# Warm-up matmuls on the Tensor engine, and an earlier, per-tile transposed-x column group at the layer boundary

A Trainium2 kernel in raw Bass, reviewed for correctness before it was run.

## The reference

~~~python
import math
import jax, jax.numpy as jnp
from jax import lax
import numpy as np
D_MODEL = 2048
BATCH = 1
SEQ = 256
DEPTH = 2
EXPAND = 2
W_MIX = EXPAND * D_MODEL
W_CONV = W_MIX // 2
CONV_GROUPS = 16
CONV_WIDTH = 3
N_RET_HEADS = 8
W_RET = W_MIX - W_CONV
RET_DV = W_RET // N_RET_HEADS
RET_DK = RET_DV // 2
W_QK = N_RET_HEADS * RET_DK
RET_CHUNK = 128
ROPE_THETA = 10000.0
NORM_EPS = 1e-6
W_IN_SPLITS = (W_CONV, W_CONV, W_CONV, W_CONV, W_QK, W_QK, W_RET, W_RET)
W_IN_TOTAL = sum(W_IN_SPLITS)
kernel_name = "hybrid_shortconv_retention_parallel_heads"
def _rmsnorm(x, gain):
    xf = x.astype(jnp.float32)
    y = xf * lax.rsqrt(jnp.mean(xf * xf, axis=-1, keepdims=True) + NORM_EPS)
    return (y * gain.astype(jnp.float32)).astype(x.dtype)
def _rope(t, positions):
    half = t.shape[-1] // 2
    inv_freq = ROPE_THETA ** (-jnp.arange(half, dtype=jnp.float32) / half)
    ang = positions.astype(jnp.float32)[..., None] * inv_freq
    cos, sin = jnp.cos(ang)[:, :, None, :], jnp.sin(ang)[:, :, None, :]
    tf = t.astype(jnp.float32)
    t1, t2 = tf[..., :half], tf[..., half:]
    return jnp.concatenate([t1 * cos - t2 * sin, t1 * sin + t2 * cos], axis=-1)
def _causal_short_conv(u, w):
    s = u.shape[1]
    up = jnp.pad(u, ((0, 0), (CONV_WIDTH - 1, 0), (0, 0)))
    return sum(w[k] * up[:, k:k + s] for k in range(CONV_WIDTH))
def _retention_chunkwise(q, k, v):
    b, s, h, dk = q.shape
    dv = v.shape[-1]
    n = s // RET_CHUNK
    log_gamma = jnp.log(1.0 - 2.0 ** (-5.0 - jnp.arange(h, dtype=jnp.float32)))
    idx = jnp.arange(RET_CHUNK, dtype=jnp.float32)
    diff = idx[:, None] - idx[None, :]
    decay_in = jnp.where(diff[None] >= 0,
                         jnp.exp(jnp.maximum(diff, 0.0)[None] * log_gamma[:, None, None]), 0.0)
    zeta = jnp.exp((RET_CHUNK - 1 - idx)[:, None] * log_gamma[None])
    xi = jnp.exp((idx + 1.0)[:, None] * log_gamma[None])
    gamma_chunk = jnp.exp(RET_CHUNK * log_gamma)
    qc = q.reshape(b, n, RET_CHUNK, h, dk)
    kc = k.reshape(b, n, RET_CHUNK, h, dk)
    vc = v.reshape(b, n, RET_CHUNK, h, dv)
    scores = jnp.einsum('bnihd,bnjhd->bnhij', qc, kc) * decay_in[None, None]
    inner = jnp.einsum('bnhij,bnjhe->bnihe', scores, vc)
    kv = jnp.einsum('bnjhd,bnjhe->bnhde', kc * zeta[None, None, :, :, None], vc)
    def step(state, kv_i):
        return gamma_chunk[None, :, None, None] * state + kv_i, state
    _, states_prev = lax.scan(step, jnp.zeros((b, h, dk, dv), jnp.float32), jnp.moveaxis(kv, 1, 0))
    states_prev = jnp.moveaxis(states_prev, 0, 1)
    cross = jnp.einsum('bnihd,bnhde->bnihe', qc, states_prev) * xi[None, None, :, :, None]
    return (inner + cross).reshape(b, s, h, dv)
def _head_groupnorm(y, gain):
    mu = jnp.mean(y, axis=-1, keepdims=True)
    var = jnp.mean(jnp.square(y - mu), axis=-1, keepdims=True)
    yn = (y - mu) * lax.rsqrt(var + NORM_EPS)
    return yn.reshape(y.shape[0], y.shape[1], -1) * gain.astype(jnp.float32)
def _mixer_layer(x, c, positions, norm_pre, norm_post, w_ada, b_ada, w_in, conv_w, gn_gain, w_out):
    b, s, _ = x.shape
    mod = jax.nn.silu(c) @ w_ada + b_ada
    shift, scale, gate = jnp.split(mod, 3, axis=-1)
    h = _rmsnorm(x, norm_pre) * (1.0 + scale[:, None, :]) + shift[:, None, :]
    z = h @ w_in
    offs = list(np.cumsum(W_IN_SPLITS)[:-1])
    gb, gcin, u, g_c, q, k, v, g_r = jnp.split(z, offs, axis=-1)
    y_conv = gb * _causal_short_conv(gcin * u, conv_w)
    y_conv = y_conv * jax.nn.silu(g_c)
    q = _rope(q.reshape(b, s, N_RET_HEADS, RET_DK), positions)
    k = _rope(k.reshape(b, s, N_RET_HEADS, RET_DK), positions) * (RET_DK ** -0.5)
    v = v.reshape(b, s, N_RET_HEADS, RET_DV).astype(jnp.float32)
    ret = _head_groupnorm(_retention_chunkwise(q, k, v), gn_gain).astype(x.dtype)
    y_ret = ret * jax.nn.silu(g_r)
    o = jnp.concatenate([y_conv, y_ret], axis=-1) @ w_out
    return x + gate[:, None, :] * _rmsnorm(o, norm_post)
def setup_inputs(seed: int = 0) -> dict:
    key = jax.random.key(seed)
    ks = jax.random.split(key, 12)
    f32 = jnp.float32
    x = jax.random.normal(ks[0], (BATCH, SEQ, D_MODEL), f32)
    c = jax.random.normal(ks[1], (BATCH, D_MODEL), f32)
    offset = jax.random.randint(ks[2], (BATCH, 1), 0, 1024, dtype=jnp.int32)
    positions = jnp.arange(SEQ, dtype=jnp.int32)[None, :] + offset
    norm_pre = 1.0 + 0.05 * jax.random.normal(ks[3], (DEPTH, D_MODEL), f32)
    norm_post = 1.0 + 0.05 * jax.random.normal(ks[4], (DEPTH, D_MODEL), f32)
    w_ada = 0.1 * D_MODEL ** -0.5 * jax.random.normal(ks[5], (DEPTH, D_MODEL, 3 * D_MODEL), f32)
    b_ada = 0.01 * jax.random.normal(ks[6], (DEPTH, 3 * D_MODEL), f32)
    w_in = D_MODEL ** -0.5 * jax.random.normal(ks[7], (DEPTH, D_MODEL, W_IN_TOTAL), f32)
    conv_w = CONV_WIDTH ** -0.5 * jax.random.normal(ks[8], (DEPTH, CONV_WIDTH, W_CONV), f32)
    gn_gain = 1.0 + 0.05 * jax.random.normal(ks[9], (DEPTH, W_RET), f32)
    w_out = W_MIX ** -0.5 * jax.random.normal(ks[10], (DEPTH, W_MIX, D_MODEL), f32)
    return {"x": x, "c": c, "positions": positions, "norm_pre": norm_pre, "norm_post": norm_post,
            "w_ada": w_ada, "b_ada": b_ada, "w_in": w_in, "conv_w": conv_w,
            "gn_gain": gn_gain, "w_out": w_out}
def reference(x, c, positions, norm_pre, norm_post, w_ada, b_ada, w_in, conv_w, gn_gain, w_out):
    for l in range(DEPTH):
        x = _mixer_layer(x, c, positions, norm_pre[l], norm_post[l], w_ada[l], b_ada[l],
                         w_in[l], conv_w[l], gn_gain[l], w_out[l])
    return x
_drawn_inputs = setup_inputs
def setup_inputs(seed=0):
    import zlib
    import numpy as np
    out = dict(_drawn_inputs(seed))
    spreads = {}
    factors = {'norm_pre': 6.423, 'norm_post': 8.0, 'b_ada': 3.971, 'gn_gain': 200.0}
    for name, (base, spread) in spreads.items():
        noise = np.random.default_rng([zlib.crc32(name.encode()), seed]).standard_normal(out[name].shape)
        drawn = base * np.exp(spread * noise) if base else spread * noise
        out[name] = __import__('jax').numpy.asarray(drawn.astype(out[name].dtype))
    for name, factor in factors.items():
        out[name] = (out[name] * factor).astype(out[name].dtype)
    return out
~~~

## The kernel before

This version passed the check below.

Parts that the change does not touch are left out, as marked.

~~~python
import math
from collections import namedtuple
from contextlib import ExitStack
from itertools import chain
import numpy as np
import concourse.bass as bass
from concourse import mybir
F32 = mybir.dt.float32
F32R = mybir.dt.float32r
I32 = mybir.dt.int32
ALU = mybir.AluOpType
ACT = mybir.ActivationFunctionType
P = 128
D = 2048
S = 256
LAYERS = 2
KT = D // P
NT = S // P
W_CONV = 2048
HEADS = 8
DK, DV = 128, 256
HALF = DK // 2
W_QK = HEADS * DK
CONV_K = 3
EPS = 1e-6
COL_GB, COL_GC, COL_U, COL_G = 0, W_CONV, 2 * W_CONV, 3 * W_CONV
COL_Q = 4 * W_CONV
COL_V = COL_Q + 2 * W_QK
COL_GR = COL_V + HEADS * DV
BLK = 512
TILES = BLK // P
CK = 4
GROUPS = KT // CK
TURNS = 4
NB = D // BLK
OUT_CH = 2 * D // (CK * P)
SLOTS = 4
RING = 4
COL = 32
QK, VV, GR, GC, UU, GG, GB = range(7)
BLOCKS = 7
BLOCK_COL = {VV: COL_V, GR: COL_GR, GC: COL_GC, UU: COL_U, GG: COL_G, GB: COL_GB}
OUT_ORDER = (0, 1, 2, 4, 5, 6, 7, 3)
PRM_B, PRM_PRE, PRM_GN, PRM_C, PRM_CW = 0, 96, 128, 160, 176
PRM = 272
Chunk = namedtuple("Chunk", "out l j b g q first last")
def chunk_table():
    table, q = [], 0
    for g in range(GROUPS):
        for b in range(BLOCKS):
            table.append(Chunk(False, 0, 0, b, g, q, True, True))
            q += 1
    for l in range(LAYERS):
        for j in range(1 if l == 0 else 0, TURNS):
            for b in range(BLOCKS):
                for g in range(GROUPS):
                    table.append(Chunk(False, l, j, b, g, q, g == 0, g == GROUPS - 1))
                q += 1
        for nb in range(NB):
            for w in range(OUT_CH):
                table.append(Chunk(True, l, nb, 0, w, q, w == 0, w == OUT_CH - 1))
            q += 1
    return table
CH = chunk_table()
AT_IN = {(c.l, c.j, c.b, c.g): n for n, c in enumerate(CH) if not c.out}
AT_OUT = {(c.l, c.j, c.g): n for n, c in enumerate(CH) if c.out}
FRONT = GROUPS * BLOCKS
NEXT = AT_IN[1, 0, 0, 0]
BY_TILES = [(AT_OUT[l, NB - 1, OUT_CH - 2], AT_OUT[l, NB - 1, OUT_CH - 1]) for l in range(LAYERS)] + [(NEXT, NEXT + 1)]
IN_RING = [(n, h) for n in range(len(CH)) if n != NEXT for h in range(2)]
RING_NO = {nh: u for u, nh in enumerate(IN_RING)}
UNITS = [(0, g, half, None) for g in range(GROUPS) for half in range(2)]
UNITS += [(1, g, None, i) for i in range(NT) for g in range(2)]
UNITS += [(1, g, half, None) for g in range(2, GROUPS) for half in range(2)]
UNIT = {u: k for k, u in enumerate(UNITS)}
COLUMNS = [(0, g, None) for g in range(GROUPS)] + [(1, g, i) for i in range(NT) for g in range(2)]
COLUMNS += [(1, g, None) for g in range(2, GROUPS)]
COLUMN = {u: k for k, u in enumerate(COLUMNS)}
FRONT_AFTER = [2, 2, 2, 2, 1, 1, 1] + [2, 1, 1, 1, 1, 1, 1] + [2, 1, 1, 1, 0, 0, 0] + [0] * BLOCKS
Steps_at = namedtuple("Steps_at", "rope radd trq qkt v scores p inner stats sgr yn mult tr yrhi yrlo"
                      " gcopy cu trc y0 conv sg gate trg ymul yhi ylo")
USUAL = Steps_at(rope=5, radd=6, trq=6, qkt=8, v=9, scores=7, p=9, inner=9, stats=11, sgr=13, yn=13, mult=14,
                 tr=14, yrhi=16, yrlo=17, gcopy=17, cu=21, trc=21, y0=23, conv=24, sg=25, gate=29, trg=29,
                 ymul=31, yhi=32, ylo=33)
FIRST = Steps_at(rope=2, radd=3, trq=4, qkt=6, v=3, scores=6, p=8, inner=9, stats=11, sgr=7, yn=13, mult=13,
                 tr=17, yrhi=19, yrlo=20, gcopy=99, cu=8, trc=9, y0=11, conv=12, sg=9, gate=10, trg=21,
                 ymul=23, yhi=24, ylo=25)
ALL_TURNS = LAYERS * TURNS
def base(t):
    return AT_IN[0, 0, 0, GROUPS - 1] if t == 0 else AT_IN[t // TURNS, t % TURNS, 0, 0]
def steps(t):
    return FIRST if t == 0 else USUAL
ADA = [(part, g) for g in range(GROUPS) for part in (1, 0)]
ADA_CHUNKS = [[base(t) + s for s in at] for t, at in (
    (1, (11, 13, 15, 17)), (1, (20, 22, 23, 25)), (2, (0, 1, 2, 4)), (2, (7, 8, 10, 12)),
    (2, (15, 16, 18, 19)), (2, (22, 23, 25, 26)), (3, (2, 4, 7, 8)), (3, (12, 13, 15, 16)))]
ADA_SUM = [base(t) + s for t, s in ((1, 18), (1, 26), (2, 5), (2, 12), (2, 20), (2, 27), (3, 10), (3, 18))]
GATE_CHUNKS, GATE_SUM, GATE_AT = (0, 2, 4, 5), 6, 7
def front_at(n, i):
    g, at = divmod(2 * GROUPS + sum(FRONT_AFTER[:n]) + i, 2 * GROUPS)
    return g, at
def on_vector(k, kc):
    return k >= 2 and kc % 2 == 1
def front_done(k, kc):
    if k < 2:
        return GROUPS * k + kc + 1
    return (0 if on_vector(k, kc) else 2 * GROUPS) + GROUPS // 2 * (k - 2) + kc // 2 + 1
def load_table():
    table = []
    def front(g, part, kc):
        table.append(("front", 2 * g + (1 - part), kc))
    for part in (1, 0):
        for kc in range(GROUPS):
            front(0, part, kc)
    for n, c in enumerate(CH):
        for m, at in enumerate(ADA_CHUNKS):
            if n in at:
                table.append(("ada", m, at.index(n)))
        if c.out and c.g in GATE_CHUNKS:
            table.append(("gate", NB * c.l + c.j, GATE_CHUNKS.index(c.g)))
        table.append(("w", n, 0))
        if n < FRONT:
            for i in range(FRONT_AFTER[n]):
                g, at = front_at(n, i)
                front(g, 1 - at // GROUPS, at % GROUPS)
    return table
LOADS = load_table()
PLACE = {what: i for i, what in enumerate(LOADS)}
def stage_values():
    at, out = [0] * SLOTS, []
    for i, (kind, n, _) in enumerate(LOADS):
        at[i % SLOTS] += 32 if kind == "w" and not CH[n].out and CH[n].b == QK else 16
        out.append(at[i % SLOTS])
    return out
STAGED = stage_values()
def build(nc, x, c, positions, norm_pre, norm_post, w_ada, b_ada, w_in, conv_w, gn_gain, w_out,
          consts, decay, out):
    ctx = ExitStack()
    with ctx:
        top = [-(-nc.sbuf_base // 64) * 64]
        def place(name, shape, dt=F32, at=None):
            offset = top[0] if at is None else at
            t = nc.alloc_sbuf_tensor_at(name, shape, dt, offset=offset)
            if at is None:
                size = 4
                for n in shape[1:]:
                    size *= n
                top[0] += -(-size // 32) * 32
            return t, offset
        def sb(name, shape, dt=F32):
            return place(name, shape, dt)[0]
        def sem(name):
            return ctx.enter_context(nc.semaphore(name))
        H, at_h = place("H", [P, KT, 2 * S], F32R)
        YC, at_yc = place("YC", [P, KT, 2 * S], F32R)
        YR, at_yr = place("YR", [P, KT, 2 * S], F32R)
        xt = sb("xt", [P, NT, D])
        stage = sb("stage", [P, SLOTS, CK, BLK])
        w_hi = sb("w_hi", [P, RING, 2, BLK], F32R)
        w_lo = sb("w_lo", [P, RING, 2, BLK], F32R)
        R1, R2, R3 = (sb(f"R{i}", [P, 4, S]) for i in (1, 2, 3))
        R4, at_r4 = place("R4", [P, 4, S])
        v_sb = sb("v_sb", [P, NT, BLK])
        dec = sb("dec", [P, 2, S])
        cos_t = sb("cos_t", [P, NT, HALF])
        sin_t = sb("sin_t", [P, NT, HALF])
        acc = sb("acc", [P, BLK])
        diag = sb("diag", [P, NT, P])
        ident = sb("ident", [P, P + HALF])
        ones = sb("ones", [P, P])
        prm = sb("prm", [P, PRM])
        mod = sb("mod", [P, LAYERS, 2 * KT])
        ga = sb("ga", [P, LAYERS, KT])
        c_silu = sb("c_silu", [P, KT])
        stats = sb("stats", [P, 4, 6])
        mv = sb("mv", [P, 4, 2])
        rs4 = sb("rs4", [P, 4])
        nb4 = sb("nb4", [P, 4])
        ssq = sb("ssq", [P, NT, NB])
        xsq = sb("xsq", [P, NT, 2])
        var2 = sb("var2", [P, 2 * NT])
        rs2 = sb("rs2", [P, 2 * NT])
        mhalf = sb("mhalf", [P, 4])
        pos_i = sb("pos_i", [P, NT], I32)
        pos_f = sb("pos_f", [P, NT])
        assert top[0] <= nc.sbuf_usable_end, top
        rows, _ = place("rows", [P, 2, D], F32, at_h)
        og, _ = place("og", [P, NT, D], F32, at_h + 4 * 2 * D)
        part, _ = place("part", [P, BLOCKS, NT, BLK], F32, at_yc)
# ... lines 190 to 197 left out
        def psum(name):
            return ctx.enter_context(nc.psum_tensor(name, [P, NT, BLK], F32))
        Z = [psum("Z0"), psum("Z1")]
        A, B = psum("A"), psum("B")
# ... lines 202 to 230 left out
        s_xt = sem("x_transposed")
        s_tmp = sem("h_full")
        s_hhi = sem("h_hi_done")
        s_h = sem("h_split")
# ... lines 235 to 338 left out
        def _(sp):
# ... lines 340 to 343 left out
            for i, (kind, n, kc) in enumerate(LOADS):
                slot = i % SLOTS
                if i >= SLOTS:
# ... lines 347 to 351 left out
                    else:
                        before = sum(a in ("ada", "gate") for a, _, _ in LOADS[:i - SLOTS])
                        sp.wait_ge(s_adac, before + 1)
                dst = stage[:, slot, :, :]
                if kind == "front":
                    part_, g = 1 - n % 2, n // 2
                    col = part_ * D + g * BLK
                    sp.dma_start(dst, rows_of(w_ada[0, :, :], kc)[:, :, col:col + BLK]).then_inc(s_stage[slot], 16)
                elif kind == "ada":
                    part_, g = ADA[n]
                    col = part_ * D + g * BLK
                    sp.dma_start(dst, rows_of(w_ada[1, :, :], kc)[:, :, col:col + BLK]).then_inc(s_stage[slot], 16)
                elif kind == "gate":
                    col = 2 * D + (n % NB) * BLK
                    sp.dma_start(dst, rows_of(w_ada[n // NB, :, :], kc)[:, :, col:col + BLK])\
                        .then_inc(s_stage[slot], 16)
                else:
# ... lines 369 to 374 left out
                    if ch.out:
                        src = rows_of(w_out[ch.l, :, :], OUT_ORDER[ch.g])[:, :, ch.j * BLK:(ch.j + 1) * BLK]
                        sp.dma_start(dst, src).then_inc(s_stage[slot], 16)
                    elif ch.b == QK:
                        src = rows_of(w_in[ch.l, :, :], ch.g)
                        for part_ in range(2):
                            col = COL_Q + part_ * W_QK + ch.j * 2 * DK
                            sp.dma_start(dst[:, :, part_ * 2 * DK:(part_ + 1) * 2 * DK],
                                         src[:, :, col:col + 2 * DK]).then_inc(s_stage[slot], 16)
                    else:
                        col = BLOCK_COL[ch.b] + ch.j * BLK
                        sp.dma_start(dst, rows_of(w_in[ch.l, :, :], ch.g)[:, :, col:col + BLK])\
                            .then_inc(s_stage[slot], 16)
                    if n == 4:
# ... lines 389 to 400 left out
        def _(act):
            N = nc.scalar
# ... lines 403 to 408 left out
            def h_unit(l, g, half, i):
                act.wait_ge(s_ga, GROUPS * l + g + 1)
                act.wait_ge(s_xt, COLUMN[l, g, i] + 1)
                if GROUPS * l + g >= 2:
                    before = GROUPS * l + g - 2
                    act.wait_ge(s_h, group_units(before // GROUPS, before % GROUPS))
                for t in unit_tiles(half):
                    k = 4 * g + t
                    src = xt_bank(l, g)[:, :, t * P:(t + 1) * P]
                    dst = tmp_buf(g)[:, t, :].rearrange("p (i n) -> p i n", i=NT)
                    if i is not None:
                        src, dst = src[:, i, :], dst[:, i, :]
                    ins = N.activation(dst, src, ACT.Identity, bias=mod[:, l, k:k + 1], scale=ga[:, l, k:k + 1])
                ins.then_inc(s_tmp, 1)
            def h_full(l, g):
                for half in range(2):
# ... lines 425 to 459 left out
            act.wait_ge(s_ones, 2)
            N.activation(c_cols[:, :, 0], prm[:, PRM_C:PRM_C + KT], ACT.Silu).then_inc(s_cs, 1)
            N.activation(c_silu[:, :], prm[:, PRM_C:PRM_C + KT], ACT.Silu).then_inc(s_cs, 1)
            act.wait_ge(s_x, 32)
            for i in range(NT):
# ... lines 465 to 467 left out
            for n, ch in enumerate(CH):
# ... lines 469 to 494 left out
                for t in turn_of(n):
# ... lines 496 to 522 left out
                    if s == at.yrhi:
                        act.wait_ge(s_tr, t + 1)
                        for e in range(TILES):
                            k = 4 * (t % TURNS) + e
                            gain = prm[:, PRM_GN + KT * (t // TURNS) + k:PRM_GN + KT * (t // TURNS) + k + 1]
                            ins = N.activation(YR[:, k, 0:S], four(A)[:, e, :], ACT.Copy, scale=gain)
                        ins.then_inc(s_yrhi, 1)
# ... lines 530 to 533 left out
                    if s == at.y0:
# ... lines 535 to 538 left out
                        for e in range(TILES):
                            w = PRM_CW + 48 * (t // TURNS) + KT * (CONV_K - 1) + 4 * (t % TURNS) + e
                            ins = N.activation(R4[:, e, :], cu_bank(t)[:, e, :], ACT.Copy, scale=prm[:, w:w + 1])
                        ins.then_inc(s_y0, 1)
                    if s == at.sg:
# ... lines 544 to 554 left out
        def _(dve):
            V = nc.vector
# ... lines 557 to 585 left out
            def mods(k, l, part_, g, bank):
                dve.wait_ge(s_sum, k + 1)
                cols = slice(part_ * KT + 4 * g, part_ * KT + 4 * g + 4)
                V.tensor_tensor(mod[:, l, cols], bank[:, 0:8:2],
                                prm[:, PRM_B + 48 * l + cols.start:PRM_B + 48 * l + cols.stop], ALU.add)\
                    .then_inc(s_mod, 1)
            def gains(l, g, count):
                dve.wait_ge(s_mod, count)
                V.scalar_tensor_tensor(ga[:, l, 4 * g:4 * g + 4], mod[:, l, KT + 4 * g:KT + 4 * g + 4], 1.0,
                                       prm[:, PRM_PRE + KT * l + 4 * g:PRM_PRE + KT * l + 4 * g + 4],
                                       ALU.add, ALU.mult).then_inc(s_ga, 1)
            def h_split(l, g, half, i=None):
                k, lo = unit_tiles(half), tokens(i)
                tmp = tmp_buf(g)[:, k.start:k.stop, lo]
                k, hi = slice(4 * g + k.start, 4 * g + k.stop), slice(S + lo.start, S + lo.stop)
                unit = UNIT[l, g, half, i]
                dve.wait_ge(s_tmp, unit + 1)
                V.tensor_copy(H[:, k, lo], tmp).then_inc(s_hhi, 1)
                dve.wait_ge(s_hhi, unit + 1)
# ... lines 605 to 673 left out
            for i, (col, n) in enumerate(((PRM_PRE, 80), (PRM_B, 96), (PRM_CW, 96))):
                dve.wait_ge(s_tp, i + 1)
                V.tensor_copy(prm[:, col:col + n], (Z[0], Z[0], Z[1])[i][:, i % 2, 0:n]).then_inc(s_prm, 1)
            dve.wait_ge(s_prm, 3)
            dve.wait_ge(s_xsq, 2)
# ... lines 679 to 688 left out
            for n, ch in enumerate(CH):
# ... lines 690 to 692 left out
                if n - 2 >= BLOCKS and n - 2 < FRONT:
# ... lines 694 to 697 left out
                    else:
                        dve.wait_ge(s_fin, n - 2 - 2 * BLOCKS + 1)
                    dst = v_sb[:, :, :] if (was.g, was.b) == (GROUPS - 1, VV) else part[:, was.b, :, :]
                    V.tensor_tensor(dst, Z[n % 2][:, :, :], part[:, was.b, :, :], ALU.add).then_inc(s_fin, 1)
                if n == NEXT + 1:
                    x_end(0)
# ... lines 704 to 760 left out
                for t in turn_of(n):
# ... lines 762 to 804 left out
                    if s == at.yrlo:
                        dve.wait_ge(s_yrhi, t + 1)
                        for e in range(TILES):
                            k = 4 * (t % TURNS) + e
                            gain = prm[:, PRM_GN + KT * (t // TURNS) + k:PRM_GN + KT * (t // TURNS) + k + 1]
                            ins = V.scalar_tensor_tensor(YR[:, k, S:2 * S], four(A)[:, e, :], gain,
                                                         YR[:, k, 0:S].bitcast(F32), ALU.mult, ALU.subtract)
# ... lines 812 to 819 left out
                    if s == at.conv:
                        dve.wait_ge(s_y0, t + 1)
                        for back in (1, 2):
                            for e in range(TILES):
                                w = PRM_CW + 48 * (t // TURNS) + KT * (CONV_K - 1 - back) + 4 * (t % TURNS) + e
                                ins = V.scalar_tensor_tensor(R4[:, e, back:S], cu_bank(t)[:, e, 0:S - back],
                                                             prm[:, w:w + 1], R4[:, e, back:S], ALU.mult, ALU.add)
                                if back == 1:
                                    me.then(ins)
# ... lines 829 to 837 left out
                        dve.wait_ge(*taken(t, GG))
                        V.tensor_tensor(gate_buf(t), z_of(t, GB), sg_buf(t), ALU.mult).then_inc(taken(t, GB)[0], 1)
                    if s == at.ymul:
                        dve.wait_ge(s_trg, t + 1)
                        dve.wait_ge(s_cv, t + 1)
                        V.tensor_tensor(R4[:, :, :], gate_bank(t), R4[:, :, :], ALU.mult).then_inc(s_ym, 1)
                    if s == at.ylo:
                        dve.wait_ge(s_yhi, t + 1)
                        k = slice(4 * (t % TURNS), 4 * (t % TURNS) + 4)
                        V.tensor_tensor(YC[:, k, S:2 * S], R4[:, :, :], YC[:, k, 0:S].bitcast(F32), ALU.subtract)\
                            .then_inc(s_ylo, 1)
            for i in range(NT):
                o_end(1, i)
                for piece in range(2):
                    x_new(1, i, piece)
        @block.gpsimd
        def _(pool):
            G = nc.gpsimd
            me = Chain(pool, s_pd)
            def step(ins):
                me.then(ins)
                me.wait()
            def rstd(k, cols):
                pool.wait_ge(s_var, k)
                G.tensor_tensor(rs2[:, cols], var2[:, cols], mhalf[:, cols], ALU.pow).then_inc(s_pow, 1)
            step(G.memset(mhalf[:, :], -0.5))
            rstd(1, slice(NT, 2 * NT))
            ang, u, m = (wide(R2)[:, i * NT * HALF:(i + 1) * NT * HALF] for i in range(3))
            pool.wait_ge(s_pos, 16 * NT)
            pool.wait_ge(s_par, 16 * 10)
            step(G.tensor_copy(pos_f[:, :], pos_i[:, :]))
            for i in range(NT):
                step(G.tensor_scalar(ang[:, i * HALF:(i + 1) * HALF], ident[:, P:P + HALF], pos_f[:, i:i + 1], None,
                                     ALU.mult))
            turn = 2 * math.pi
            c1 = round(turn * 2 ** 9) / 2 ** 9
            c2 = round((turn - c1) * 2 ** 21) / 2 ** 21
            c3 = turn - c1 - c2
            whole = 1.5 * 2 ** 23
            for scale in (2.0 ** 20, 2.0 ** 10, 1.0):
                step(G.tensor_scalar(m, ang, 1.0 / (turn * scale), None, ALU.mult))
                step(G.tensor_scalar(m, m, whole, None, ALU.add))
                step(G.tensor_scalar(m, m, whole, None, ALU.subtract))
                for piece in (c1, c2, c3):
                    step(G.tensor_scalar(u, m, piece * scale, None, ALU.mult))
                    step(G.tensor_tensor(ang, ang, u, ALU.subtract))
            edge = float(np.nextafter(np.float32(math.pi), np.float32(0)))
            step(G.tensor_scalar(ang, ang, edge, None, ALU.min))
            step(G.tensor_scalar(ang, ang, -edge, None, ALU.max))
            pool.sem_inc(s_ang, 1)
            pool.wait_ge(s_sin, 2)
            half_angle = cos_t[:, :, :]
            step(G.tensor_tensor(half_angle, half_angle, half_angle, ALU.mult))
            step(G.tensor_scalar(half_angle, half_angle, -2.0, 1.0, ALU.mult, ALU.add))
            pool.sem_inc(s_tab, 1)
            for t in range(ALL_TURNS):
                pool.wait_ge(s_mv, t + 1)
                if t:
                    pool.wait_ge(s_yn, t)
                me.then(G.tensor_scalar(rs4[:, :], mv[:, :, 1], EPS, None, ALU.add))
                me.wait()
                me.then(G.tensor_tensor(rs4[:, :], rs4[:, :], mhalf[:, :], ALU.pow))
                me.then(G.tensor_scalar(nb4[:, :], mv[:, :, 0], -1.0, None, ALU.mult))
                me.wait()
                G.tensor_tensor(nb4[:, :], nb4[:, :], rs4[:, :], ALU.mult).then_inc(s_rs, 1)
                if t == TURNS - 1:
                    for i in range(NT):
                        rstd(2 + 2 * i, slice(i, i + 1))
                        rstd(3 + 2 * i, slice(NT + i, NT + i + 1))
            for i in range(NT):
                rstd(6 + i, slice(i, i + 1))
        @block.tensor
        def _(pe):
            T = nc.tensor
            I = ident[:, 0:P]
            def z_wait(n):
                ch = CH[n]
                if not ch.first or ch.q < 2:
                    return
                if ch.q - 2 < BLOCKS:
                    pe.wait_ge(s_part, ch.q - 1)
                elif ch.q - 2 < FRONT:
                    pe.wait_ge(s_fin, ch.q - 1 - BLOCKS)
                else:
                    pe.wait_ge(*z_free(ch.q - 2))
            def products(n, h, i):
                ch = CH[n]
                z = Z[ch.q % 2]
                for a in (2 * h, 2 * h + 1):
                    if ch.out:
                        k = CK * OUT_ORDER[ch.g] + a
                        y, k = (YC, k) if k < KT else (YR, k - KT)
                    else:
                        y, k = H, CK * ch.g + a
                    hh, hl = y[:, k, i * P:(i + 1) * P], y[:, k, S + i * P:S + (i + 1) * P]
                    hi, lo = w_bufs(n, h)
                    wh, wl = hi[:, a % 2, :], lo[:, a % 2, :]
                    stop = ch.last and a == CK - 1
                    T.matmul(z[:, i, :], hh, wh, start=ch.first and a == 0, stop=False)
                    T.matmul(z[:, i, :], hh, wl, start=False, stop=False)
                    ins = T.matmul(z[:, i, :], hl, wh, start=False, stop=stop)
                if i == 0 and ch.out and ch.last and h == 1:
                    ins.then_inc(s_o0, 1)
                if i == NT - 1:
                    ins.then_inc(s_pe, 1)
            def by_tiles(pair):
                z_wait(pair[0])
                for i in range(NT):
                    for n in pair:
                        if n == NEXT + 1 and i == 0:
                            pe.wait_ge(s_diag, 2 + 2)
                            for g in range(2):
                                x_columns(1, g, 1)
                        if n == NEXT + 1 and i == 1:
                            pe.wait_ge(s_tmp, group_units(1, 0))
                            x_columns(1, 2)
                        for h in range(2):
                            if n >= NEXT and not CH[n].out:
                                pe.wait_ge(s_h, UNIT[1, n - NEXT, None, i] + 1)
                            if i == 0:
                                pe.wait_ge(s_lo, 2 * n + h + 1)
                            products(n, h, i)
            def front_chunk(k, kc):
                i = PLACE["front", k, kc]
                pe.wait_ge(s_stage[i % SLOTS], STAGED[i])
                if kc == 0 and k >= 2:
                    pe.wait_ge(s_mod, k - 1)
                for a in range(CK):
                    last = GROUPS - 1 if k < 2 else GROUPS - 2
                    ins = T.matmul(A[COL * a:COL * (a + 1), k % 2, :], c_cols[:, CK * kc + a, :],
                                   stage[:, i % SLOTS, a, :], start=kc == 0, stop=kc == last)
                ins.then_inc(s_front, 1)
            def over_partitions(bank, src=acc):
                for t in range(TILES):
                    ins = T.matmul(bank[:, 2 * t:2 * t + 2], src[:, t * P:(t + 1) * P], ones[:, 0:2],
                                   start=True, stop=True)
                ins.then_inc(s_sum, 1)
            def x_columns(l, g, tile=None):
                for i in range(NT) if tile is None else (tile,):
                    for t in range(4):
                        k = 4 * g + t
                        ins = T.matmul(xt_bank(l, g)[:, i, t * P:(t + 1) * P], xt[:, i, k * P:(k + 1) * P],
                                       diag[:, i, :], start=True, stop=True)
                ins.then_inc(s_xt, 1)
            def turned(dst, src):
                for e in range(4):
                    for i in range(NT):
                        ins = T.transpose(dst[:, e, i * P:(i + 1) * P], src[:, i, e * P:(e + 1) * P], I)
                return ins
            pe.wait_ge(s_par, 16 * 10)
            for i, n in enumerate((80, 96, 96)):
                src = (1, 0, 2)[i]
                T.transpose((Z[0], Z[0], Z[1])[i][:, i % 2, 0:n], R1[0:n, src, 0:P], ident[0:n, 0:n]).then_inc(s_tp, 1)
            pe.wait_ge(s_cs, 2)
            for k in range(2):
                for kc in range(GROUPS):
                    front_chunk(k, kc)
                pe.wait_ge(s_row, k + 1)
                over_partitions(A[:, k % 2, :], front_acc(k))
                if k == 0:
                    pe.wait_ge(s_diag, 2)
                    x_columns(0, 0)
            for n, ch in enumerate(CH):
                if n == NEXT:
                    pe.wait_ge(s_diag, 2 + 1)
                    for g in range(2):
                        x_columns(1, g, 0)
                for pair in BY_TILES:
                    if n == pair[1]:
                        by_tiles(pair)
                if n not in chain(*BY_TILES):
                    z_wait(n)
                    for h in range(2):
                        if not ch.out and ch.b == QK and ch.j == 0:
                            pe.wait_ge(s_h, UNIT[ch.l, ch.g, h, None] + 1)
                        if ch.out and ch.j == 0 and h == 0:
                            g = OUT_ORDER[ch.g]
                            pe.wait_ge(s_ylo if g < GROUPS else s_yrlo, TURNS * ch.l + g % GROUPS + 1)
                        pe.wait_ge(s_lo, 2 * n + h + 1)
                        for i in range(NT):
                            products(n, h, i)
                if n < FRONT and ch.g < GROUPS - 1:
                    for i in range(FRONT_AFTER[n]):
                        g, at = front_at(n, i)
                        if not on_vector(2 * g + at // GROUPS, at % GROUPS):
                            front_chunk(2 * g + at // GROUPS, at % GROUPS)
                    if ch.b == 1:
                        pe.wait_ge(s_tmp, group_units(0, ch.g))
                        x_columns(0, ch.g + 1)
                    if ch.b in (3, 5):
                        k = 2 * (ch.g + 1) + (ch.b == 5)
                        pe.wait_ge(s_row, k + 1)
                        over_partitions(A[:, k % 2, :], front_acc(k))
                if n == NEXT + 1:
                    pe.wait_ge(s_tmp, group_units(1, 1))
                    x_columns(1, 3)
                for m, at_n in enumerate(ADA_SUM):
                    if n == at_n:
                        pe.wait_ge(s_adac, GROUPS * (m + 1))
                        pe.wait_ge(s_mod, 2 * GROUPS + m)
                        t, s = max((t, n - base(t)) for t in turn_of(n))
                        if s < USUAL.scores:
                            pe.wait_ge(s_ym, t)
                        elif s < USUAL.tr:
                            pe.wait_ge(s_p, t + 1)
                        else:
                            pe.wait_ge(s_yrlo, t + 1)
                        over_partitions(A[:, 0, :])
                if ch.out and ch.g == GATE_SUM:
                    m = NB * ch.l + ch.j
                    pe.wait_ge(s_adac, GROUPS * (2 * GROUPS + m + 1))
                    pe.wait_ge(s_cv, TURNS * (ch.l + 1))
                    if m:
                        pe.wait_ge(s_gp, m)
                    T.matmul(B[:, 0, :], ones[:, :], acc[:, :], start=True, stop=True).then_inc(s_gsum, 1)
                for t in turn_of(n):
                    at, s = steps(t), n - base(t)
                    if s == at.trq:
                        pe.wait_ge(s_rope, t + 1)
                        if t == 0:
                            pe.wait_ge(s_tmp, group_units(0, GROUPS - 1))
                        else:
                            pe.wait_ge(s_cv, t)
                            pe.wait_ge(s_yn, t)
                        if t == TURNS:
                            pe.wait_ge(s_tmp, group_units(1, GROUPS - 1))
                        turned(four(B), tok(R1)).then_inc(s_trq, 1)
                    if s == at.scores:
                        pe.wait_ge(s_qkt, t + 1)
                        if t:
                            pe.wait_ge(s_ym if t > 1 else s_cv, t)
                        pe.wait_ge(s_mod, 2 * GROUPS + sum(m_at + 2 <= n for m_at in ADA_SUM))
                        for h in range(2):
                            q, k = R3[:, h, :], R3[:, 2 + h, :]
                            T.matmul(A[:, h, 0:S], k[:, 0:P], q, start=True, stop=True)
                            ins = T.matmul(A[:, h, S:S + P], k[:, P:S], q[:, P:S], start=True, stop=True)
                        ins.then_inc(s_sc, 1)
                    if s == at.inner:
                        pe.wait_ge(s_p, t + 1)
                        if t == 0:
                            pe.wait_ge(s_fin, 3 * BLOCKS - BLOCKS + VV + 1)
                        else:
                            pe.wait_ge(*taken(t, VV))
                        for h in range(2):
                            v0, v1 = (v_sb[:, i, h * DV:(h + 1) * DV] for i in range(NT))
                            p = p_buf(t)
                            T.matmul(B[:, h, 0:DV], p[:, h, 0:P], v0, start=True, stop=True)
                            T.matmul(B[:, h, DV:2 * DV], p[:, h, P:2 * P], v0, start=True, stop=False)
                            ins = T.matmul(B[:, h, DV:2 * DV], p[:, h, 2 * P:3 * P], v1, start=False, stop=True)
                        ins.then_inc(s_in, 1)
                    if s == at.tr:
                        pe.wait_ge(s_mult, t + 1)
                        pe.wait_ge(s_p, t + 1 if t else 2)
                        pe.wait_ge(s_mod, 2 * GROUPS + sum(m_at + 2 <= n for m_at in ADA_SUM))
                        if t == 1:
                            pe.wait_ge(s_yrlo, 1)
                        turned(four(A), yn_buf(t)).then_inc(s_tr, 1)
                    if s == at.trc:
                        pe.wait_ge(*taken(t, UU))
                        if t:
                            pe.wait_ge(s_yn, t + 1)
                        else:
                            pe.wait_ge(s_p, 1)
                        if t == 1:
                            pe.wait_ge(s_ym, 1)
                        turned(cu_bank(t), cu_buf(t)).then_inc(s_trc, 1)
                    if s == at.trg:
                        pe.wait_ge(*taken(t, GB))
                        pe.wait_ge(s_yrlo if t else s_yn, t + 1 if t else 2)
                        pe.wait_ge(s_mod, 2 * GROUPS + sum(m_at + 2 <= n for m_at in ADA_SUM))
                        turned(gate_bank(t), gate_buf(t)).then_inc(s_trg, 1)
def constants():
    f = (np.float32(10000.0) ** (-np.arange(HALF, dtype=np.float32) / np.float32(HALF))).astype(np.float32)
    cst = np.zeros((P, P + HALF), np.float32)
    cst[:, :P] = np.eye(P, dtype=np.float32)
    cst[:, P:] = f[None, :]
    gamma = 1.0 - 2.0 ** (-5.0 - np.arange(HEADS))
    diff = np.arange(S)[None, :] - np.arange(P)[:, None]
# ... lines 1116 to 1118 left out
_INS = ["x", "c", "positions", "norm_pre", "norm_post", "w_ada", "b_ada", "w_in", "conv_w", "gn_gain", "w_out"]
def kernel(**inputs):
# ... lines 1121 to 1124 left out
    for name in _INS:
        a = np.ascontiguousarray(inputs[name])
        arrays[f"in_{name}"] = a
        args.append(nc.dram_tensor(f"in_{name}", a.shape, mybir.dt.from_np(a.dtype), kind="ExternalInput").ap())
    for name, a in zip(("consts", "decay"), constants()):
        arrays[name] = a
        args.append(nc.dram_tensor(name, a.shape, F32, kind="ExternalInput").ap())
    args.append(nc.dram_tensor("out", (1, S, D), F32, kind="ExternalOutput").ap())
# ... lines 1133 to 1136 left out
~~~

## The change

The change keeps the Tensor engine busy across the gaps before the main chunk loop and at the boundary between the two layers, so that its clock does not fall back to the idle rate. It adds `bridge`, a short run of matmuls whose result is never used, aimed at PSUM banks that are about to be overwritten. It also splits `x_columns(1, 2)` into two token tiles and issues tile 0 ahead of the first products of layer 1. `COLUMNS` and `COLUMN` are renumbered so that the Scalar engine's waits on `s_xt` follow the new issue order.

~~~diff
--- before.py
+++ after.py
@@ -72,11 +72,11 @@
 UNITS = [(0, g, half, None) for g in range(GROUPS) for half in range(2)]
 UNITS += [(1, g, None, i) for i in range(NT) for g in range(2)]
 UNITS += [(1, g, half, None) for g in range(2, GROUPS) for half in range(2)]
 UNIT = {u: k for k, u in enumerate(UNITS)}
-COLUMNS = [(0, g, None) for g in range(GROUPS)] + [(1, g, i) for i in range(NT) for g in range(2)]
-COLUMNS += [(1, g, None) for g in range(2, GROUPS)]
+COLUMNS = [(0, g, None) for g in range(GROUPS)] + [(1, g, i) for i in range(NT) for g in range(3)] + [(1, 3, None)]
 COLUMN = {u: k for k, u in enumerate(COLUMNS)}
+COLUMN[1, 2, None] = COLUMN[1, 2, NT - 1]
 FRONT_AFTER = [2, 2, 2, 2, 1, 1, 1] + [2, 1, 1, 1, 1, 1, 1] + [2, 1, 1, 1, 0, 0, 0] + [0] * BLOCKS
 Steps_at = namedtuple("Steps_at", "rope radd trq qkt v scores p inner stats sgr yn mult tr yrhi yrlo"
                       " gcopy cu trc y0 conv sg gate trg ymul yhi ylo")
 USUAL = Steps_at(rope=5, radd=6, trq=6, qkt=8, v=9, scores=7, p=9, inner=9, stats=11, sgr=13, yn=13, mult=14,
@@ -944,14 +944,15 @@
                 z_wait(pair[0])
                 for i in range(NT):
                     for n in pair:
                         if n == NEXT + 1 and i == 0:
+                            bridge(B[:, 1, :], 4)
                             pe.wait_ge(s_diag, 2 + 2)
                             for g in range(2):
                                 x_columns(1, g, 1)
                         if n == NEXT + 1 and i == 1:
                             pe.wait_ge(s_tmp, group_units(1, 0))
-                            x_columns(1, 2)
+                            x_columns(1, 2, 1)
                         for h in range(2):
                             if n >= NEXT and not CH[n].out:
                                 pe.wait_ge(s_h, UNIT[1, n - NEXT, None, i] + 1)
                             if i == 0:
@@ -966,8 +967,11 @@
                     last = GROUPS - 1 if k < 2 else GROUPS - 2
                     ins = T.matmul(A[COL * a:COL * (a + 1), k % 2, :], c_cols[:, CK * kc + a, :],
                                    stage[:, i % SLOTS, a, :], start=kc == 0, stop=kc == last)
                 ins.then_inc(s_front, 1)
+            def bridge(dst, times):
+                for _ in range(times):
+                    T.matmul(dst[:, 0:2 * P], I, prm[:, 0:2 * P], start=True, stop=True)
             def over_partitions(bank, src=acc):
                 for t in range(TILES):
                     ins = T.matmul(bank[:, 2 * t:2 * t + 2], src[:, t * P:(t + 1) * P], ones[:, 0:2],
                                    start=True, stop=True)
@@ -996,13 +1000,18 @@
                 over_partitions(A[:, k % 2, :], front_acc(k))
                 if k == 0:
                     pe.wait_ge(s_diag, 2)
                     x_columns(0, 0)
+            bridge(Z[0][:, 0, :], 8)
             for n, ch in enumerate(CH):
                 if n == NEXT:
+                    z_wait(n)
+                    bridge(Z[ch.q % 2][:, 0, :], 4)
                     pe.wait_ge(s_diag, 2 + 1)
                     for g in range(2):
                         x_columns(1, g, 0)
+                    pe.wait_ge(s_tmp, UNIT[1, 0, None, 0] + 1)
+                    x_columns(1, 2, 0)
                 for pair in BY_TILES:
                     if n == pair[1]:
                         by_tiles(pair)
                 if n not in chain(*BY_TILES):
~~~

## The check

The check is the build for the chip, then a run in the instruction-level simulator with its race detector on. The run must end, and the outputs must be finite and agree with the reference within bounds. The ways it can end:

A. it passes
B. a data race: two accesses to the same memory (SBUF, PSUM or DRAM) that nothing orders, a PSUM bank conflict among them
C. a semaphore race: a wait that different increments can meet, or an increment or clear that is not ordered with a wait and can change what the wait sees
D. deadlock or hang: instructions wait on each other for ever, whether the build finds the cycle, the simulator stops, or the run times out
E. NaN or inf turns up in an output or on the way
F. wrong values: finite, but they differ from the reference by more than the check allows
G. a read of memory that was never written or still holds another tile's data, or an access out of bounds
H. the build refuses the kernel: no space, an operand or instruction that the hardware rules do not allow, or a check of the builder such as low-precision accumulation
I. the chip stops the program with an error

## The review, before the run

**`s_xt` numbering.** This is the riskiest bookkeeping.
- The new table is (0,0..3)=0..3, (1,0,0)=4, (1,1,0)=5, (1,2,0)=6, (1,0,1)=7, (1,1,1)=8, (1,2,1)=9, (1,3,None)=10.
- PE first issues the four layer-0 groups. At `n == NEXT` it issues (1,0,0), (1,1,0), (1,2,0). `by_tiles` then issues (1,0,1) and (1,1,1) at i=0 and (1,2,1) at i=1. `x_columns(1, 3)` follows.
- The order matches one for one, and each call increments once, so the total is 11.
- `h_unit` for group 2 looks up `COLUMN[1, 2, None]` = 9 and waits for 10, so both tiles are present. Group 3 waits for 11. Unit (1,0,None,1) waits for 8.

**A[:, 0, :] reused by `x_columns(1, 2, 0)`.**
- The old waits imply that groups 0 and 2 share one PSUM pair and groups 1 and 3 the other. `x_columns(1, 2)` waited on `group_units(1, 0)` and `x_columns(1, 3)` on `group_units(1, 1)`.
- `UNIT[1, 0, None, 0]` is 8, so the new wait is `s_tmp >= 9`. The Scalar engine has then read all four tiles of group 0, token tile 0.
- Token tile 1 lies in another 2 KiB bank. It is rewritten only after `group_units(1, 0)` = 11.
- Nothing else takes tile 0's bank before group 2 is read. `trq` at `t == TURNS` waits for all units, and scores come after it through `s_qkt`.

**Source data for the early tile.**
- It reads `xt[:, 0, 1024:1536]`, the second half of the row, which the old code read only after `s_diag >= 4`.
- `s_diag >= 3` covers tile 0's diagonal, which holds the rstd of the whole new row. `xsq` is `[P, NT, 2]`, one sum per piece, so both pieces of tile 0 must be finished first.
- The code that writes them is hidden, so this place deserves the least trust.

**Deadlock.**
- The new `s_tmp >= 9` wait needs unit 8, which needs `s_xt >= 5`, already issued. The old code soon waited for `s_h >= 9`, which implies `s_tmp >= 9`, and no PE increment stood between.
- The earlier `z_wait(NEXT)` waits for layer 0's output block 2 to leave Z. The normalised row behind `s_diag >= 3` already requires that. `by_tiles` repeats the same wait harmlessly.

**Bridge into Z[0] before the loop.**
- The parameter transposes used Z[0], and the Vector engine copied them out into `prm`.
- PE has passed `pe.wait_ge(s_diag, 2)`. The layer-0 diagonal comes after `dve.wait_ge(s_prm, 3)` on the Vector engine, so both the Z reads and the `prm` writes are ordered.

**Bridge operand.** Columns 0:256 of `prm` lie within the 272 filled by three copies (96..175, 0..95, 176..271), on all 128 partitions. `ident` is covered by `s_par`. Shapes are K=128, M=128, N=256 fp32, within one bank.

**Bridge into Z at NEXT.** It runs after `z_wait(n)`. The following product has `start=True` on the same bank, so no residue is accumulated. The preceding output block is in the other Z pair.

**Bridge into B[:, 1, :].**
- The last user was the conv of turn 3. PE waited for `s_cv >= TURNS` in the gate sum.
- The gate sums write only `B[:, 0, :]`. Live tile-0 columns also sit in bank 0 of the pair.
- `x_columns(1, g, 1)` overwrites bank 1 with `start=True` before raising `s_xt`.

**PSUM collisions.** While the Scalar engine reads tile 0 of group 1, PE writes B[:, 0], then the bridge writes B[:, 1]. The bank read, A[:, 0], is neither. The Trainium skill's PSUM page bars different engines from one bank and quadrant at once, and that is respected.

**Semaphore races.** `bridge` increments nothing. `s_tmp` and `s_xt` still have one visible producer engine each. `bridge` is defined after `by_tiles` but before any call.

**Numerics.** The real matmuls keep their operands, so the values do not change.

Chances: A 92%, B 3%, C 0.5%, D 1.5%, E 0.5%, F 1%, G 0.5%, H 0.5%, I 0.5%.

Forecast: A.

## The result

The version passed the check. It also gave the right result on a Trainium2 chip.

## An earlier try

An earlier version of this change failed with a data race:

~~~text
RaceCondition: Single-core race (core 0)
WRITE(xt_52) without proper synchronization with prior op READ(xt_52) which is PE instruction #3813, but this WRITE is only synchronized with PE instructions through #3787.
Prior Instruction I-9892 :  PE Matmult out=[dt.float32@Z1_set:[[1024, 128], [1, 512]]] in=[dt.float32@xt_52_set:[[4096, 128], [1, 512]], dt.float32@ident_66_set:[[192, 128], [1, 128]]] start_tensor_calc=True stop_tensor_calc=True tile_size=(128, 128) tile_position=(0, 0) 
Current Instruction I-4384 : DVE TensorScalarPtr wait:S[o_gated]>=4 out=[dt.float32@xt_52_set:[[4096, 128], [1, 1024]]] in=[dt.float32@og_84_set:[[4096, 128], [1, 1024]], dt.float32@rs2_79_set:[[4, 128], [1, 1]], dt.float32@xt_52_set:[[4096, 128], [1, 1024]]] op0=AluOpType.mult reverse0=False op1=AluOpType.add reverse1=False apply_transpose=False is_tensor_scalar_addr=False is_scalar_tensor_tensor=True is_tensor_tensor_scan=False negate_second_output=False  update:S[x_new]++1
~~~

From that version to this one:

~~~diff
--- before.py
+++ after.py
@@ -939,19 +939,19 @@
                 if i == 0 and ch.out and ch.last and h == 1:
                     ins.then_inc(s_o0, 1)
                 if i == NT - 1:
                     ins.then_inc(s_pe, 1)
             def by_tiles(pair):
                 z_wait(pair[0])
                 for i in range(NT):
                     for n in pair:
                         if n == NEXT + 1 and i == 0:
-                            bridge(B[:, 1, :], 2)
+                            bridge(B[:, 1, :], 4)
                             pe.wait_ge(s_diag, 2 + 2)
                             for g in range(2):
                                 x_columns(1, g, 1)
                         if n == NEXT + 1 and i == 1:
                             pe.wait_ge(s_tmp, group_units(1, 0))
                             x_columns(1, 2, 1)
                         for h in range(2):
                             if n >= NEXT and not CH[n].out:
                                 pe.wait_ge(s_h, UNIT[1, n - NEXT, None, i] + 1)
@@ -964,19 +964,19 @@
                 if kc == 0 and k >= 2:
                     pe.wait_ge(s_mod, k - 1)
                 for a in range(CK):
                     last = GROUPS - 1 if k < 2 else GROUPS - 2
                     ins = T.matmul(A[COL * a:COL * (a + 1), k % 2, :], c_cols[:, CK * kc + a, :],
                                    stage[:, i % SLOTS, a, :], start=kc == 0, stop=kc == last)
                 ins.then_inc(s_front, 1)
             def bridge(dst, times):
                 for _ in range(times):
-                    T.matmul(dst, I, xt[:, 0, 0:BLK], start=True, stop=True)
+                    T.matmul(dst[:, 0:2 * P], I, prm[:, 0:2 * P], start=True, stop=True)
             def over_partitions(bank, src=acc):
                 for t in range(TILES):
                     ins = T.matmul(bank[:, 2 * t:2 * t + 2], src[:, t * P:(t + 1) * P], ones[:, 0:2],
                                    start=True, stop=True)
                 ins.then_inc(s_sum, 1)
             def x_columns(l, g, tile=None):
                 for i in range(NT) if tile is None else (tile,):
                     for t in range(4):
                         k = 4 * g + t
@@ -995,23 +995,23 @@
             pe.wait_ge(s_cs, 2)
             for k in range(2):
                 for kc in range(GROUPS):
                     front_chunk(k, kc)
                 pe.wait_ge(s_row, k + 1)
                 over_partitions(A[:, k % 2, :], front_acc(k))
                 if k == 0:
                     pe.wait_ge(s_diag, 2)
                     x_columns(0, 0)
-            bridge(Z[0][:, 0, :], 4)
+            bridge(Z[0][:, 0, :], 8)
             for n, ch in enumerate(CH):
                 if n == NEXT:
                     z_wait(n)
-                    bridge(Z[ch.q % 2][:, 0, :], 2)
+                    bridge(Z[ch.q % 2][:, 0, :], 4)
                     pe.wait_ge(s_diag, 2 + 1)
                     for g in range(2):
                         x_columns(1, g, 0)
                     pe.wait_ge(s_tmp, UNIT[1, 0, None, 0] + 1)
                     x_columns(1, 2, 0)
                 for pair in BY_TILES:
                     if n == pair[1]:
                         by_tiles(pair)
                 if n not in chain(*BY_TILES):
~~~

## Which parts matter

Each of these was run through the same check:

- the change without its part at lines 1000 to 1002 (from `for n, ch in enumerate(CH):`) of the kernel before: passed the check
- the change without its part at lines 1005 to 1005 (from `for pair in BY_TILES:`) of the kernel before: deadlocked ("DeadlockException: Deadlock detected! / simulate(): machine quiescent with 13 timeline(s) still parked — deadlock: /   core 0 I-10025: parked on SemWait { wait: SyncWait { sync_type: semaphore, id: 134, ant_name: Some("h_split"), wait_mode: sem_ge_imm, wait_value: Some(15), wait_reg: None }, receive_overhead_ns: 12 }")

## Why

**`s_xt` counts.** PE raises `s_xt` once per `x_columns` call, and the Scalar engine waits by index with `act.wait_ge(s_xt, COLUMN[l, g, i] + 1)`. The new table needs eleven increments. Four come from layer 0, then (1,0,0), (1,1,0), (1,2,0) in the `NEXT` branch, (1,0,1), (1,1,1) and (1,2,1) in `by_tiles`, and (1,3) last. Table order and issue order agree.

The run without the part at line 1005 shows what one missing call costs. That part is the `s_tmp` wait and `x_columns(1, 2, 0)`, so the table still promises eleven increments but PE makes ten.

- In PE code order, the last call left is `x_columns(1, 3)` at `n == NEXT + 1`. It makes the tenth increment.
- Later in PE code order, chunk `NEXT + 3` waits for `UNIT[1, 3, 0, None] + 1` = 15 on `s_h`, which is `sem("h_split")`.
- The Vector engine's `h_split` for that unit waits for `s_tmp` 15. The Scalar engine's unit waits for `s_xt` at `COLUMN[1, 3, None] + 1` = 11.
- PE is the only visible source of `s_xt`, and it has none left to give.

The tool reported `ant_name: Some("h_split")` with `wait_value: Some(15)`. The links between are counted from the code.

**Alias for group 2.** `COLUMN[1, 2, None] = COLUMN[1, 2, NT - 1]` gives index 9, so group 2 waits for 10, when both tiles exist. Aliasing it to tile 0 (index 6) would let the wait pass before tile 1 was written (not run).

**The bank reused early.** `pe.wait_ge(s_tmp, UNIT[1, 0, None, 0] + 1)` waits for 9. By then the Scalar engine has read tile 0 of group 0. Tile 1 is still held back by `pe.wait_ge(s_tmp, group_units(1, 0))`. Issuing the early columns without the wait could overwrite columns still being read, if groups 0 and 2 share a bank as the waits suggest (not run).

**What the bridge reads.** The earlier try used `xt[:, 0, 0:BLK]` as the moving operand. The racing matmul wrote Z1. The chunk at `NEXT` has q = 28 + 21 + 4 = 53, which is odd, so this was the bridge in the `NEXT` branch.

That bridge stands before `pe.wait_ge(s_diag, 2 + 1)`, while the Vector engine may still be updating `xt`. The Vector write was ordered with PE only through #3787, and the bridge read was #3813. A result nobody uses still makes its operand a real read.

The passing version reads `prm[:, 0:2 * P]`. The only visible writes of `prm` are the three copies at the start, so no visible later writer can collide. Twice as many matmuls over half the columns stream the same total.

**What the bridge writes.** Each target is rewritten by a matmul with `start=True`. `z_wait(n)` guards the Z bank at `NEXT`. `Z[0]` before the loop follows `pe.wait_ge(s_diag, 2)`. `B[:, 1, :]` follows the gate sum's `pe.wait_ge(s_cv, TURNS * (ch.l + 1))`.

The run without the part at lines 1000 to 1002 drops both Z bridges and the added `z_wait(n)`, and it passes. They carry no correctness, and the early columns do not depend on that `z_wait`.

**Not settled.** The bodies of `xt_bank`, `group_units`, `x_end` and the diagonal code are left out. That the second half of `xt` tile 0 is ready at `s_diag` 3 rests on the pass with the race detector on. No run removes the B bridge, and no timing is shown.

## On a chip

This version also gave the right result on a Trainium2 chip, so the values are confirmed for that run. Speed is left open: the Trainium skill's "TensorE: Matmul & The Clock Gate" page says the array drops to half clock after an idle window of about 3.4 µs, and nothing shown measures whether these bridges prevent that.

## The review in hindsight

The forecast was right. The deciding step was writing the `COLUMNS` order out as eleven numbers and matching it with PE's issue order. The deadlock in the run without `x_columns(1, 2, 0)` agrees with that count: both units of the last group need `s_xt` at 11.

There is one real gap. Under "Bridge operand" the review checked that `prm` columns 0:256 had been filled, and under "Bridge into Z[0] before the loop" that the fill was ordered before the first bridge. It did not ask whether anything writes `prm` later, while a bridge at the layer boundary may still be reading it. That write-after-read side is what broke the earlier try, with `xt` as operand. For `prm` the printed code shows no later writer: only the three `V.tensor_copy(prm[:, col:col + n], ...)` copies write it in the lines shown. The conclusion stands, but that suspicion was not closed by a line.

Naming the readiness of the second half of `xt` tile 0 as least trusted was fair, since its writers are left out.

## What to carry to other kernels

A filler matmul whose result is discarded still reads its operands and writes its bank. Check its reads against later writers as well as its writes against earlier readers, and prefer an operand that nothing rewrites. When waits use an index into an issue-order table, recount every increment in program order after splitting or moving a call: in this kernel one missing increment of `s_xt` was reported as a wait on `h_split`, with the waits of two other engines in between.
